# A change to a kernel

A Trainium2 kernel in Tile. Each change is traced through the code before it is run; then its result is given, and at the end why.

## The inputs

From the reference program:

~~~python
D_MODEL = 1024
BATCH = 1
SEQ = 128
DEPTH = 2
DEC_BATCH = 1
DEC_SEQ = 512
PAST_LEN = 128
GRID_W = 64
HEAD_DIM = 64
N_HEADS_NA = 8
N_HEADS_RWKV = 8
N_HEADS_DIFF = 8
D_NA = N_HEADS_NA * HEAD_DIM
D_RWKV = N_HEADS_RWKV * HEAD_DIM
D_DIFF = N_HEADS_DIFF * 2 * HEAD_DIM
NA_KH = 8
NA_KW = 16
DECAY_LORA = 64
ICL_LORA = 64
GATE_LORA = 128
P_RWKV = 3 * D_RWKV + DECAY_LORA + ICL_LORA + GATE_LORA
P_EVEN = 3 * D_NA + P_RWKV
RWKV_SPLITS = (D_RWKV, 2 * D_RWKV, 3 * D_RWKV, 3 * D_RWKV + DECAY_LORA, 3 * D_RWKV + DECAY_LORA + ICL_LORA)
D_FF = -(-(8 * D_MODEL) // (3 * 256)) * 256
N_EVEN = (DEPTH + 1) // 2
N_ODD = DEPTH // 2
Q_BLOCK = 128
ROPE_F = HEAD_DIM // 4
ROPE_BASE = 10000.0
NORM_EPS = 1e-6
GN_EPS = 64e-5
kernel_name = "hybrid_diffusion_na_rwkv7_diffattn_step"
~~~

The reference program's inputs, by name, type and shape:

~~~text
x_prompt: float32 [1, 128, 1024]
x_sample: float32 [1, 512, 1024]
c: float32 [1, 1024]
cache_na_k: float32 [1, 1, 128, 8, 64]
cache_na_v: float32 [1, 1, 128, 8, 64]
state_rwkv: float32 [1, 1, 2, 8, 64, 64]
cache_diff_k: float32 [1, 1, 128, 8, 128]
cache_diff_v: float32 [1, 1, 128, 8, 128]
c_ctx: float32 [1024]
w_ada: float32 [2, 1024, 6144]
b_ada: float32 [2, 6144]
norm_mix: float32 [2, 1024]
norm_ffn: float32 [2, 1024]
norm_final: float32 [1024]
w_in_even: float32 [1, 1024, 3328]
w_out_even: float32 [1, 1024, 1024]
na_rpb: float32 [1, 8, 15, 31]
rw_mu: float32 [1, 2, 1792]
rw_w0: float32 [1, 2, 512]
rw_w2: float32 [1, 2, 64, 512]
rw_a0: float32 [1, 2, 512]
rw_a2: float32 [1, 2, 64, 512]
rw_kk: float32 [1, 512]
rw_ka: float32 [1, 512]
rw_bonus: float32 [1, 2, 8, 64]
rw_g2: float32 [1, 128, 512]
rw_lnw: float32 [1, 512]
rw_lnb: float32 [1, 512]
w_qkv_diff: float32 [1, 1024, 3072]
w_out_diff: float32 [1, 1024, 1024]
diff_lam_q: float32 [1, 2, 64]
diff_lam_k: float32 [1, 2, 64]
diff_subln: float32 [1, 128]
ffn_w1: float32 [2, 1024, 2816]
ffn_w3: float32 [2, 1024, 2816]
ffn_w2: float32 [2, 2816, 1024]
~~~

## The kernel

This version passes the check below. Parts that the changes do not touch are left out, as marked.

~~~python
import math
from contextlib import ExitStack
import numpy as np
import concourse.bass as bass
import concourse.tile as tile
from concourse import mybir
from concourse._compat import with_exitstack
F32 = mybir.dt.float32
F32R = mybir.dt.float32r
I32 = mybir.dt.int32
AF = mybir.ActivationFunctionType
ALU = mybir.AluOpType
AX = mybir.AxisListType
PSUM = bass.MemoryType.PSUM
P = 128
D = 1024
KT = D // P
TS = 512
TP = 128
T = TS + TP
HT = T // 2
GW = 64
NFF = 22
HFF = NFF // 2
NCH = T // 64
LAST = 4
NTN = 8
NTD = 8
NWS = 3
LB = 1
LC = 1
WMAX = KT * P
NEG = -1.0e30
NORM_EPS = 1e-6
GN_EPS = 64e-5
LAM_INIT = 0.8 - 0.6 * math.exp(-0.3 * 1)
CDEC = math.exp(-0.5)
RPW = 64
NA_TILES = ((0, 2), (0, 3), (1, 3), (2, 2))
NA_KIND = (0, 1, 1, 2)
NA_COFF = (16, 0, 0, 0)
NA_MW = (256, 384, 256)
NA_MO = (0, 256, 640)
SMALL = {}
_o = 0
for _n, _w in (("norm", 40), ("bada", 96), ("mu", 28), ("w0", 8), ("a0", 8), ("kk", 4), ("ka", 4),
               ("lnw", 4), ("lnb", 4), ("bon", 8), ("c", 16), ("sub", 1)):
    SMALL[_n] = (_o, _w)
    _o += _w
NSMALL = _o
CONST = {}
# ... lines 52 to 56 left out
NCONST = _o
NKEEP = CONST["ind8"][0]
def bc(ap, pos, n):
    l = [list(x) for x in ap.ap]
    l.insert(pos, [0, n])
    return bass.AP(ap.tensor, ap.offset, l)
@with_exitstack
def tile_backbone(ctx: ExitStack, tc: tile.TileContext, I, O, stop=99):
    nc = tc.nc
    V, A, G, PE, SY = nc.vector, nc.scalar, nc.gpsimd, nc.tensor, nc.sync
    const = ctx.enter_context(tc.tile_pool(name="const", bufs=1))
    SM = ctx.enter_context(tc.tile_pool(name="SM", bufs=4))
    uid = [0]
    def nm(s):
        uid[0] += 1
        return f"{s}{uid[0]}"
    cur = {"lo": V}
    def unit(shape, dt=F32, name="u"):
        return cur["u"].tile(shape, dt, tag="u", name=nm(name))
    def tmp(shape, dt=F32, name="t", pool=None):
        return (pool or cur["t"]).tile(shape, dt, tag="t", name=nm(name))
    def dbg(name, ap):
        if name in O:
            SY.dma_start(O[name], ap)
    small = const.tile([P, NSMALL], F32, name="small")
    SY.dma_start(small, I["small"])
    cst = const.tile([P, NKEEP], F32, name="cst")
    SY.dma_start(cst, I["const"][:, 0:NKEEP])
    def sv(n):
        o, w = SMALL[n]
        return small[:, o:o + w]
    def cv(n):
        o, w = CONST[n]
        return cst[:, o:o + w] if o < NKEEP else cur["cst"][:, o - NKEEP:o - NKEEP + w]
    ident, e0, gm = cv("ident"), cv("e0"), cv("gm")
    ones32 = const.tile([P, 32], F32, name="ones32")
    G.memset(ones32, 1.0)
    ada = [const.tile([P, 48, 2], F32, name="ada0"), const.tile([P, 48, 2], F32, name="ada1")]
    gsc = const.tile([P, 4, KT, 2], F32, name="gsc")
    def ps1(pool, name="ps"):
        return pool.tile([P, 512], F32, tag="ps", name=nm(name))
    def ps2(pool, name="pp"):
        return pool.tile([P, 2, 512], F32, tag="pp", name=nm(name))
    def pair(pool, name="pr"):
        return [ps1(pool, name), ps1(pool, name)]
    def hv(ap, h):
        return ap[:, HT * h:HT * h + HT]
    cs = const.tile([P, KT, 32], F32, name="cs")
    G.memset(cs, 0.0)
    A.activation(cs[:, :, 0:2], sv("c").rearrange("p (k s) -> p k s", s=2), AF.Silu)
    def ada_chunk(l, n, pool, tp=None):
        pa = ps1(pool, "pa")
        wts = []
        for k in range(KT):
            w = tmp([P, 512], name="wa", pool=tp)
            SY.dma_start(w, I["w_ada"][l, n, :, k, :])
            wts.append(w)
        for hi in range(2):
            for g in range(4):
                k = g + 4 * hi
                PE.matmul(pa[32 * g:32 * g + 32, :], lhsT=cs[:, k, :], rhs=wts[k],
                          start=hi == 0, stop=hi == 1, skip_group_check=True)
        sb = tmp([P, 512], name="adas", pool=tp)
        A.copy(sb, pa)
        pt = ps1(pool, "pt")
        for j in range(4):
            PE.transpose(pt[:, 128 * j:128 * j + 128], sb[:, 128 * j:128 * j + 128], ident)
        V.tensor_reduce(out=ada[l][:, 4 * n:4 * n + 4, :],
                        in_=pt.rearrange("p (j g m) -> p j m g", j=4, g=4)[:, :, 0:2, :], axis=AX.X, op=ALU.add)
        b = sv("bada")[:, 48 * l + 4 * n:48 * l + 4 * n + 4]
        V.tensor_tensor(ada[l][:, 4 * n:4 * n + 4, :], ada[l][:, 4 * n:4 * n + 4, :], bc(b, 2, 2), ALU.add)
    def ada_gain(l, which):
        i = 2 * l + which
        g = sv("norm")[:, 8 * i:8 * i + 8]
        V.scalar_tensor_tensor(out=gsc[:, i], in0=ada[l][:, 24 * which + 8:24 * which + 16, :], scalar=1.0,
                               in1=bc(g, 2, 2), op0=ALU.add, op1=ALU.mult)
    def rsqrt4(pss, eps, scale, floor=None, np_=P, ng=4, pool=None):
        pool = pool or SM
        m = pool.tile([P, 160], F32, tag="rm", name=nm("rm"), bufs=1)[0:np_]
        if floor is not None:
            V.tensor_scalar_max(m, pss, floor)
        else:
            V.tensor_scalar(m, pss, scale, eps, op0=ALU.mult, op1=ALU.add)
        s = pool.tile([P, 160], F32, tag="rs", name=nm("rs"), bufs=1)[0:np_]
        V.tensor_scalar(s.bitcast(I32), m.bitcast(I32), -0.5, float(0x5F3759DF), op0=ALU.mult, op1=ALU.add)
        t = pool.tile([P, 160], F32, tag="rt", name=nm("rt"), bufs=1)[0:np_]
        for _ in range(3):
            V.tensor_tensor(t, s, s, ALU.mult)
            V.scalar_tensor_tensor(out=t, in0=t, scalar=-0.5, in1=m, op0=ALU.mult, op1=ALU.mult)
            V.scalar_tensor_tensor(out=s, in0=t, scalar=1.5, in1=s, op0=ALU.add, op1=ALU.mult)
        r4 = (tmp([P, T], name="r4").rearrange("p (a b) -> p a b", a=4) if pool is not SM else
              SM.tile([P, 4, 160], F32, tag="r4", name=nm("r4"), bufs=1))[0:np_, 0:ng]
        V.tensor_tensor(r4, bc(s, 1, ng), bc(gm[0:np_, 0:ng], 2, 160), ALU.mult)
        return r4.rearrange("p a b -> p (a b)")
    def norm_apply(xs, pr, i, shift):
        hh, hl = [], []
        for u in range(KT // 2):
            a = unit([P, 2, T], F32R, "hh")
            b = unit([P, 2, T], F32R, "hl")
            for j in range(2):
# ... lines 157 to 161 left out
                for s, (c0, c1) in enumerate(((0, TS), (TS, T))):
                    A.activation(hf[:, c0:c1], t[:, c0:c1], AF.Identity, scale=gsc[:, i, k, s:s + 1],
                                 bias=shift[:, k, s:s + 1])
                A.copy(a[:, j], hf)
                V.tensor_sub(b[:, j], hf, a[:, j])
                hh.append(a[:, j])
                hl.append(b[:, j])
        return hh, hl
    AHEAD = [0]
    fill = [None]
    class later:
        def __enter__(self):
            if fill[0] is not None:
                self.at = tc.cur_priority
                tc.cur_priority = fill[0]
        def __exit__(self, *a):
            if fill[0] is not None:
                fill[0] = tc.cur_priority
                tc.cur_priority = self.at
    def load_w(src, kn, cols):
        at = tc.cur_priority
        tc.cur_priority = max(0, at - AHEAD[0])
        raw = cur["wr"].tile([P, kn * cols], F32, tag="wr", name=nm("wr"))
        n = kn * cols
        SY.dma_start(raw[:, 0:n], src)
        wh = cur["ws"].tile([P, kn * cols], F32R, tag="wh", name=nm("wh"))
        wl = cur["ws"].tile([P, kn * cols], F32R, tag="wl", name=nm("wl"))
        A.copy(wh[:, 0:n], raw[:, 0:n])
        cur["lo"].tensor_tensor(wl[:, 0:n], raw[:, 0:n], wh[:, 0:n], ALU.subtract)
        tc.cur_priority = at
        return (wh[:, 0:n].rearrange("p (k c) -> p k c", k=kn), wl[:, 0:n].rearrange("p (k c) -> p k c", k=kn))
    def psum(tag):
        if tag in "at":
            return [cur["p"].tile([P, 512], F32, tag=tag, name=nm("ps")) for _ in range(2)]
        pr = cur["p"].tile([P, 2, 512], F32, tag=tag, name=nm("pp"))
        return [pr[:, 0], pr[:, 1]]
    def one(tag="t"):
        return cur["p"].tile([P, 512], F32, tag=tag, name=nm("ps"))
    rot = [0]
    def turn():
        rot[0] += 1
        return "sast"[rot[0] % 4]
    def proj(ws, hh, hl, pp, halves=(0, 1)):
        kn = len(hh)
        wk = [(wh[:, j, :], wl[:, j, :]) for wh, wl in ws for j in range(wh.shape[1])]
        for h in halves:
            for k, (wh, wl) in enumerate(wk):
                for wi, (wt, ht) in enumerate(((wh, hh[k]), (wh, hl[k]), (wl, hh[k]))):
                    with later():
                        PE.matmul(pp[h][:, 0:HT], lhsT=wt, rhs=ht[:, HT * h:HT * h + HT],
                                  start=k == 0 and wi == 0, stop=k == kn - 1 and wi == 2)
        return pp
    def resid(xk, pp, gate, m, halves=(0, 1), nx=None):
        for h in halves:
            for s, (c0, c1) in enumerate(((0, TS), (TS, T))):
                a, b = max(c0, HT * h), min(c1, HT * h + HT)
                if a < b:
                    V.scalar_tensor_tensor(out=xk[:, a:b], in0=pp[h][:, a - HT * h:b - HT * h], scalar=gate[:, m, s:s + 1],
                                           in1=xk[:, a:b], op0=ALU.mult, op1=ALU.add)
            if nx is not None:
                nx.add(m, h)
    def split(src):
        hs, ls = [], []
        for i, t in enumerate(src):
            if i % 2 == 0:
                a = unit([P, 2, T], F32R, "sh")
                b = unit([P, 2, T], F32R, "sl")
            A.copy(a[:, i % 2], t)
            V.tensor_sub(b[:, i % 2], t, a[:, i % 2])
            hs.append(a[:, i % 2])
            ls.append(b[:, i % 2])
        return hs, ls
    class Norm:
        def __init__(self, xs):
            self.xs, self.acc, self.n = xs, {}, {0: 0, 1: 0}
        def add(self, k, h):
            x = self.xs[k][:, HT * h:HT * h + HT]
            if self.n[h] == 0:
                self.acc[h] = cur["ac"].tile([P, HT], F32, tag="acc", name=nm("acc"))
                A.activation(self.acc[h], x, AF.Square)
            else:
                sq = tmp([P, T], name="sq")[:, 0:HT]
                A.activation(sq, x, AF.Square)
                V.tensor_tensor(self.acc[h], self.acc[h], sq, ALU.add)
            self.n[h] += 1
        def rms(self, h):
            assert self.n[h] == KT
            acc = self.acc[h]
            pss = one()
            for j in range(2):
                PE.matmul(pss[32 * j:32 * j + 32, 0:160], lhsT=ones32, rhs=acc[:, 160 * j:160 * j + 160],
                          start=True, stop=True, skip_group_check=True)
            r2 = rsqrt4(pss[0:64, 0:160], NORM_EPS, 1.0 / D, np_=64, ng=2)
            pr = one()
            PE.matmul(pr[:, 0:HT], lhsT=e0[0:64], rhs=r2, start=True, stop=True)
            return pr[:, 0:HT]
    class HNorm(Norm):
        def __init__(self, xs, i, shift):
            super().__init__(xs)
            self.i, self.shift, self.hh, self.hl = i, shift, [], []
        def done(self, h):
            pr = self.rms(h)
            c = slice(HT * h, HT * h + HT)
            for k in range(KT):
                if h == 0:
                    if k % 2 == 0:
                        a, b = unit([P, 2, T], F32R, "hh"), unit([P, 2, T], F32R, "hl")
                    self.hh.append(a[:, k % 2])
                    self.hl.append(b[:, k % 2])
                t = tmp([P, T], name="xn")[:, 0:HT]
                V.tensor_tensor(t, self.xs[k][:, c], pr, ALU.mult)
                hf = tmp([P, T], name="hf")[:, 0:HT]
                for s, (c0, c1) in enumerate(((0, TS), (TS, T))):
                    b0, b1 = max(c0, HT * h) - HT * h, min(c1, HT * h + HT) - HT * h
                    if b0 < b1:
                        A.activation(hf[:, b0:b1], t[:, b0:b1], AF.Identity, scale=gsc[:, self.i, k, s:s + 1],
                                     bias=self.shift[:, k, s:s + 1])
                A.copy(self.hh[k][:, c], hf)
                V.tensor_sub(self.hl[k][:, c], hf, self.hh[k][:, c])
    def load_x(pool=None):
        xs = []
        for u in range(KT // 2):
            x = unit([P, 2, T], name="x") if pool is None else pool.tile([P, 2, T], F32, tag="x", name=nm("x"))
            SY.dma_start(x, I["xT"][:, 2 * u:2 * u + 2, :])
            xs += [x[:, 0], x[:, 1]]
        return xs
    def sumsq(xs):
        acc = tmp([P, T], name="acc")
        for k in range(KT):
            if k == 0:
                A.activation(acc, xs[k], AF.Square)
            else:
                sq = tmp([P, T], name="sq")
                A.activation(sq, xs[k], AF.Square)
                V.tensor_tensor(acc, acc, sq, ALU.add)
        return acc
    def norm_bcast(acc, pp):
        pss = ps2(pp, "pss")
        for j in range(4):
            PE.matmul(pss[32 * j:32 * j + 32, 0, 0:160], lhsT=ones32, rhs=acc[:, 160 * j:160 * j + 160],
                      start=True, stop=True, skip_group_check=True)
        r4 = rsqrt4(pss[:, 0, 0:160], NORM_EPS, 1.0 / D)
        pr = ps2(pp, "pr")
        for h in range(2):
            PE.matmul(pr[:, h, 0:HT], lhsT=e0, rhs=r4[:, HT * h:HT * h + HT], start=True, stop=True)
        return pr
    def ffn(l, hh, hl, xs, nx):
        gate = ada[l][:, 40:48, :]
        with tc.tile_pool(name=f"xf{l}", bufs=6, reuse_waits="tile") as X:
            for half in range(2):
                gh, gl = [], []
                for f in range(HFF):
                    ft = half * HFF + f
                    p1 = proj([load_w(I["w1"][l, ft], KT, 128)], hh, hl, psum("s"))
                    p3 = proj([load_w(I["w3"][l, ft], KT, 128)], hh, hl, psum("at"[f % 2]))
                    s1 = tmp([P, T], name="s1")
                    if f % 2 == 0:
                        ga = X.tile([P, 2, T], F32R, tag="g", name=nm("gh"))
                        gb = unit([P, 2, T], F32R, "gl")
                    for h in range(2):
                        A.activation(hv(s1, h), p1[h][:, 0:HT], AF.Silu)
                        V.tensor_tensor(hv(s1, h), hv(s1, h), p3[h][:, 0:HT], ALU.mult)
                    A.copy(ga[:, f % 2], s1)
                    V.tensor_sub(gb[:, f % 2], s1, ga[:, f % 2])
                    gh.append(ga[:, f % 2])
                    gl.append(gb[:, f % 2])
                def down(m, halves):
                    w2 = I["w2"][l, half, m]
                    pm = proj([load_w(w2[:, 0:6 * P], 6, 128), load_w(w2[:, 6 * P:], HFF - 6, 128)], gh, gl, psum(turn()),
                              halves)
                    resid(xs[m], pm, gate, m, halves, nx if half == 1 else None)
                if half == 0:
                    for m in range(KT):
                        down(m, (0, 1))
            for m in range(KT - LAST):
                down(m, (0, 1))
            for h in range(2):
                for m in range(KT - LAST, KT):
                    down(m, (h,))
                nx.done(h)
    du = tc.dram_tile([4, 4, P, T], F32, name="du")
    dn = tc.dram_tile([3, 4, P, T], F32, name="dn")
    do = tc.dram_tile([8, P, T], F32, name="do")
    def rpool(st, name, bufs, **kw):
        return st.enter_context(tc.tile_pool(name=name, bufs=bufs, side="right", reuse_waits="tile", **kw))
    def lpool(st, name, bufs, **kw):
        return st.enter_context(tc.tile_pool(name=name, bufs=bufs, reuse_waits="tile", **kw))
    def prio(n):
        tc.cur_priority = n
    with tc.tile_pool(name="c0", bufs=1) as c0:
        rst = ExitStack()
        UA = rpool(rst, "UA", 8)
        cur["u"] = UA
        with ExitStack() as st:
# ... lines 356 to 359 left out
            WA = lpool(st, "WAi", 18)
# ... lines 361 to 368 left out
        cur["cst"] = c0.tile([P, NCONST - NKEEP], F32, name="cst2")
# ... lines 370 to 372 left out
        muc = c0.tile([P, 14], F32, name="muc")
        V.tensor_tensor(muc, mu[:, 0], mu[:, 1], ALU.add)
        V.tensor_scalar(muc, muc, -1.0, 1.0, op0=ALU.mult, op1=ALU.add)
        w0h = c0.tile([P, 8], F32, name="w0h")
        V.tensor_scalar_mul(w0h, sv("w0"), 0.5)
        a0h = c0.tile([P, 8], F32, name="a0h")
        V.tensor_scalar_mul(a0h, sv("a0"), 0.5)
        kac = c0.tile([P, 4], F32, name="kac")
        V.tensor_scalar(kac, sv("ka"), -1.0, 1.0, op0=ALU.mult, op1=ALU.add)
        w2a2 = c0.tile([P, 2, 512], F32, name="w2a2")
        SY.dma_start(w2a2, I["w2a2"])
        g2 = c0.tile([P, 512], F32, name="g2")
        SY.dma_start(g2, I["g2"])
        zt = c0.tile([P, T], F32, name="zt")
        G.memset(zt, 1.0)
        G.memset(zt.rearrange("p (c t) -> p c t", t=64)[:, :, 0], 0.0)
        lora = c0.tile([P, T], F32, name="lora")
        glo = c0.tile([P, T], F32, name="glo")
        lst = ExitStack()
        R = lpool(lst, "rw", 1)
        TE = lpool(lst, "TE", 4)
        TM = lpool(lst, "TM", 2)
        TG = lpool(lst, "TG", 3)
# ... lines 396 to 401 left out
        RS = rpool(rst, "RSa", 1)
        def halves(src):
            return [load_w(src[:, 512 * i:512 * i + 512], 4, 128) for i in range(2)]
        def half_proj(ws, h):
            ps = ps1(pp, "pj")
            k = 0
            for wh, wl in ws:
                for j in range(wh.shape[1]):
                    for wi, (wt, ht) in enumerate(((wh, hh[k]), (wh, hl[k]), (wl, hh[k]))):
                        with later():
                            PE.matmul(ps[:, 0:HT], lhsT=wt[:, j, :], rhs=ht[:, HT * h:HT * h + HT],
                                      start=k == 0 and wi == 0, stop=k == KT - 1 and wi == 2)
                    k += 1
            return ps
# ... lines 416 to 453 left out
        def rv_proj(i, t0, p):
            rv = tmp([P, T], name="rv")
            yield from rw_proj(t0 + p, rv)
            G.dma_start(du[i, p], rv)
        def g_proj():
            yield from rw_proj(13, glo)
            A.activation(glo, glo, AF.Tanh, scale=0.5)
            V.tensor_scalar(glo, glo, 0.5, 0.5, op0=ALU.mult, op1=ALU.add)
        def qk_proj(which, p):
            t = tmp([P, T], name="qk")
            ws = halves(I["w_in_qk"][4 * which + p])
            for h in range(2):
                A.copy(hv(t, h), half_proj(ws, h)[:, 0:HT])
                if h == 0:
                    yield 3.2
            G.dma_start(dn[which, p], t)
            if which >= 1:
                G.dma_start(O["na_kT" if which == 1 else "na_vT"][p], t[:, TS:T])
            yield 3.2
        def proj_units():
            seq = [(g_proj,), (kkrv_proj, 1), (kkrv_proj, 2), (kkrv_proj, 3)]
            seq += [(qk_proj, w, p) for p in range(4) for w in range(3)]
            for f_, *args in seq:
                yield from f_(*args)
        def run(gen):
            for _ in gen:
                pass
# ... lines 481 to 492 left out
        def c64(ap):
            return ap.rearrange("p (c t) -> p c t", t=64)
        def role(tag, shape, bufs):
            return R.tile(shape, F32, tag=tag, name=nm(tag), bufs=bufs)
        alt = [None]
        def role2(p, tag, shape, bufs):
            return R.tile(shape, F32, tag=tag, name=nm(tag), bufs=bufs)
        def cps(tag, bufs):
            return qc.tile([P, 512], F32, tag=tag, name=nm(tag), bufs=bufs)
        def rev(ap):
            l = [list(x) for x in ap.ap]
            st_, n = l[-1]
            l[-1] = [-st_, n]
            return bass.AP(ap.tensor, ap.offset + st_ * (n - 1), l)
        BXB = 3
        mk = cv("mk")
        HS = [slice(0, 64), slice(64, 128)]
        OWN = HS
        OTH = [HS[1], HS[0]]
        St = [[c0.tile([P, 2, P], F32, name=nm("S")) for _ in range(2)] for _ in range(2)]
# ... lines 513 to 515 left out
        def chunk(d, i):
            return i if d == 0 else (i + 2) % NCH
# ... lines 518 to 619 left out
        def mid(p, x):
            Am, scr2 = x["Am"], x["scr2"]
            SY.dma_start(St[0][0], I["s0"][:, p].rearrange("d k v -> k d v"))
            MT = role("MT", [P, 2, NCH, 64], 1)
            UV = {}
# ... lines 625 to 641 left out
            AXV = role("BX", [P, NCH, P], BXB)
# ... lines 643 to 657 left out
            MF = tmp([P, 2 * NCH, 32], name="MF", pool=TM)
            MTv = MT.rearrange("p h c t -> p (h c) t")
            FR = [slice(0, 32), slice(64, 96)]
            GR = [slice(32, 64), slice(96, 128)]
# ... lines 662 to 746 left out
            def gps():
                return [cps("c", 2), cps("c", 2)]
# ... lines 749 to 785 left out
        def open_b():
            rst.close()
            N = rpool(rst, "na", 1)
            TN = rpool(rst, "TN", NTN)
            TD = rpool(rst, "TD", NTD)
            qn = rpool(rst, "qn", 2, space=PSUM)
            qa = rpool(rst, "qa", 1, space=PSUM)
            return N, TN, TD, qn, qa
        def dense_b(N, TN, TD, qn, qa):
            nam = N.tile([P, 896], F32, name="nam")
            SY.dma_start(nam, I["na_mask"])
            z128 = N.tile([P, P], F32, name="z128")
            G.memset(z128, 0.0)
            def softmax_rows(sps, bm, n):
                s = tmp([P, 512], name="s", pool=TN)
                mx = SM.tile([P, 2], F32, tag="mx", name=nm("mx"), bufs=8)
                V.tensor_tensor_reduce(out=s[:, 0:n], in0=sps, in1=bm, scale=-0.125, scalar=1.0e38, op0=ALU.add,
                                       op1=ALU.min, accum_out=mx[:, 0:1])
                sm = SM.tile([P, 2], F32, tag="sm", name=nm("sm"), bufs=8)
                A.activation(s[:, 0:n], s[:, 0:n], AF.Exp, scale=-1.0, bias=mx[:, 0:1], accum_out=sm[:, 0:1])
                V.reciprocal(sm[:, 1:2], sm[:, 0:1])
                V.tensor_scalar_mul(s[:, 0:n], s[:, 0:n], sm[:, 1:2])
                return s, n
            def turn_rows(s, n):
                pt = ps1(qn, "pt")
                for i in range(n // 128):
                    PE.transpose(pt[:, 128 * i:128 * i + 128], s[:, 128 * i:128 * i + 128], ident)
                st = tmp([P, 512], name="st", pool=TN)
                A.copy(st[:, 0:n], pt[:, 0:n])
                return st
            def na_pair(p):
                q, k, vf = [N.tile([P, T], F32, tag=f"nqk{i}", name=nm("nqk"), bufs=2) for i in range(3)]
                for i, x in enumerate((q, k, vf)):
                    SY.dma_start(x, dn[i, p])
                vv = N.tile([P, 6, P], F32, tag="nv", name=nm("nv"), bufs=2)
# ... lines 821 to 827 left out
                ck = N.tile([P, P], F32, tag="nck", name=nm("nck"), bufs=2)
# ... lines 829 to 831 left out
                for hh_ in range(2):
                    h = 2 * p + hh_
                    bt = N.tile([P, 8, 48], F32, tag="bt", name=nm("bt"))
# ... lines 835 to 837 left out
                    for kd in range(3):
                        nk = NA_MW[kd]
                        bm = N.tile([P, 128 + nk], F32, tag=f"bm{kd}{hh_}", name=nm("bm"), bufs=1)
# ... lines 841 to 847 left out
                def stage_a(b):
                    out = []
                    if b < 4:
                        t0, nt = NA_TILES[b]
                        nk = 128 * nt
                    for hh_ in range(2):
                        hs = slice(64 * hh_, 64 * hh_ + 64)
                        sp = ps1(qn, "sna")
                        qs = q[hs, 128 * b:128 * b + 128]
                        if b < 4:
                            PE.matmul(sp[:, 0:128], lhsT=qs, rhs=ck[hs, :], start=True, stop=True)
                            PE.matmul(sp[:, 128:128 + nk], lhsT=qs, rhs=k[hs, 128 * t0:128 * t0 + nk], start=True, stop=True)
                            out.append(softmax_rows(sp[:, 0:128 + nk], bms[hh_][NA_KIND[b]], 128 + nk))
                        else:
                            PE.matmul(sp[:, 0:128], lhsT=qs, rhs=k[hs, TS:T], start=True, stop=True)
                            out.append(softmax_rows(sp[:, 0:128], z128, 128))
                    return out
                def stage_b(b, ss):
                    sts = [turn_rows(*x) for x in ss]
                    if b < 4:
                        t0, nt = NA_TILES[b]
                    vi = [0] + [1 + t0 + i for i in range(nt)] if b < 4 else [5]
                    po = ps1(qn, "po")
                    for i, v_ in enumerate(vi):
                        for hh_ in range(2):
                            hs = slice(64 * hh_, 64 * hh_ + 64)
                            PE.matmul(po[hs, 0:128], lhsT=vv[:, v_, hs], rhs=sts[hh_][:, 128 * i:128 * i + 128],
                                      start=i == 0, stop=i == len(vi) - 1, skip_group_check=True)
                    A.copy(ot[:, 128 * b:128 * b + 128], po[:, 0:128])
                def end():
                    SY.dma_start(do[p], ot)
                return stage_a, stage_b, end
            todo = [(0, n) for n in range(4, 12)] + [(1, n) for n in range(12)]
            prev = None
            for p in range(4):
                sa, sb, end = na_pair(p)
                for b in range(5):
                    x = sa(b)
                    if prev is not None:
                        prev[0](*prev[1:3])
                        if prev[3]:
                            prev[3]()
                    prev = (sb, b, x, end if b == 4 else None)
                    ada_chunk(*todo[5 * p + b], qa, tp=TD)
            prev[0](*prev[1:3])
            prev[3]()
        def base(p):
            return 1000000 + 100000 * p
        prio(100000)
        cur["lo"] = G
        fill[0] = 5000000
        run(proj_units())
        low, fill[0] = fill[0], None
# ... lines 901 to 924 left out
        if stop <= 3:
            return
        ada_gain(0, 1)
        ada_gain(1, 0)
        ada_gain(1, 1)
        prio(3000000)
    cur["t"] = ctx.enter_context(tc.tile_pool(name="TT", bufs=5))
    cur["wr"] = ctx.enter_context(tc.tile_pool(name="WR", bufs=2))
    cur["ws"] = ctx.enter_context(tc.tile_pool(name="WS", bufs=3))
    XP = ctx.enter_context(tc.tile_pool(name="XP", bufs=4))
    cur["u"] = ctx.enter_context(tc.tile_pool(name="U", bufs=14))
    cur["ac"] = ctx.enter_context(tc.tile_pool(name="AC", bufs=2))
    PP = ctx.enter_context(tc.tile_pool(name="PP", bufs=1, space=PSUM))
    class Bufs:
        def tile(self, shape, dt, tag, name):
            return PP.tile(shape, dt, tag=tag, name=name, bufs=2)
    cur["p"] = Bufs()
    def w_out(src, xs, gate, oh, ol):
        def go(q, halves, m, nx=None):
            pm = proj([load_w(src[m][:, 512 * q:512 * q + 512], 4, 128)], oh[4 * q:4 * q + 4], ol[4 * q:4 * q + 4],
                      psum(turn()), halves)
            resid(xs[m], pm, gate, m, halves, nx)
        return go
    AHEAD[0] = 600
    xs = load_x(XP)
    oh, ol = [], []
    for p in range(8):
        t = tmp([P, T], name="o")
        SY.dma_start(t, do[p])
        if p % 2 == 0:
            a, b = unit([P, 2, T], F32R, "sh"), unit([P, 2, T], F32R, "sl")
        A.copy(a[:, p % 2], t)
        V.tensor_sub(b[:, p % 2], t, a[:, p % 2])
        oh.append(a[:, p % 2])
        ol.append(b[:, p % 2])
    wo = w_out(I["w_out0"], xs, ada[0][:, 16:24, :], oh, ol)
    for m in range(KT):
        wo(0, (0, 1), m)
    nx = HNorm(xs, 1, ada[0][:, 24:32, :])
    for h in range(2):
        for m in range(KT):
            wo(1, (h,), m, nx)
        nx.done(h)
    hh, hl = nx.hh, nx.hl
    del oh, ol, a, b, wo
    dbg("d_x1", xs[3])
    if stop <= 4:
        return
    nx = HNorm(xs, 2, ada[1][:, 0:8, :])
    ffn(0, hh, hl, xs, nx)
    hh, hl = nx.hh, nx.hl
    dbg("d_x2", xs[3])
    if stop <= 5:
        return
    prio(4000000)
    with tc.tile_pool(name="c1", bufs=1, reuse_waits="tile") as c1, tc.tile_pool(name="VT", bufs=2, reuse_waits="tile") as VT, \
            tc.tile_pool(name="m1", bufs=2, reuse_waits="tile") as m1, \
            tc.tile_pool(name="TA", bufs=5, reuse_waits="tile") as TA:
        subs = c1.tile([P, 1], F32, name="subs")
        V.tensor_scalar_mul(subs, sv("sub"), 1.0 - LAM_INIT)
        nlam = c1.tile([P, 1], F32, name="nlam")
        rope = c1.tile([P, 2, TS], F32, name="rope")
# ... lines 987 to 991 left out
        ls = c1.tile([P, 2], F32, name="ls")
        V.tensor_reduce(out=ls, in_=lt, axis=AX.X, op=ALU.add)
# ... lines 994 to 997 left out
        def v_pair(p, tags):
            src = I["w_v1"][:, 2048 * p:2048 * p + 2048]
            ws = [load_w(src[:, 1024 * i:1024 * i + 1024], 4, 256) for i in range(2)]
            vt = VT.tile([P, 5, 256], F32, tag="v", name=nm("vt"))
            pp = None
            for i in range(5):
                if i % 2 == 0:
                    pp = one(tags)
                acc = pp[:, 256 * (i % 2):256 * (i % 2) + 256]
                for k in range(KT):
                    wh, wl = ws[k // 4]
                    for wi, (wt, ht) in enumerate(((wh, hh[k]), (wh, hl[k]), (wl, hh[k]))):
                        with later():
                            PE.matmul(acc, lhsT=ht[:, 128 * i:128 * i + 128], rhs=wt[:, k % 4, :],
                                      start=k == 0 and wi == 0, stop=k == KT - 1 and wi == 2, skip_group_check=True)
                A.copy(vt[:, i], acc)
            SY.dma_start(O["df_v"][:, 256 * p:256 * p + 256], vt[:, 4])
            return vt
        def qk_head(h, tags):
            res = []
            for which in range(2):
                pj = proj([load_w(I["w_qk1"][8 * which + h], KT, 128)], hh, hl, psum(tags[which]))
                t = tmp([P, T], name="qk")
                for hf in range(2):
                    A.activation(hv(t, hf), pj[hf][:, 0:HT], AF.Copy, scale=0.125 if which == 0 else 1.0)
                if which == 1:
                    SY.dma_start(O["df_kT"][h], t[:, TS:T])
                sw = tmp([P, TS], name="sw")
                V.stream_shuffle(out=sw, in_=t[:, 0:TS], mask=swp)
                G.tensor_tensor(sw, sw, rope[:, 1], ALU.mult)
                V.tensor_tensor(t[:, 0:TS], t[:, 0:TS], rope[:, 0], ALU.mult)
                V.tensor_tensor(t[:, 0:TS], t[:, 0:TS], sw, ALU.add)
                if which == 0:
                    qs = [m1.tile([P, T], F32R, tag=f"q{s}", name=nm("q")) for s in range(2)]
                    for s in range(2):
                        a, b = slice(64 * s, 64 * s + 64), slice(64 - 64 * s, 128 - 64 * s)
                        A.copy(qs[s][a], t[a])
                        V.tensor_sub(qs[s][b], t[a], qs[s][a])
                    res.append(qs)
                else:
                    ks = [m1.tile([P, P + T], F32R, tag=f"k{s}", name=nm("k")) for s in range(3)]
                    ck = tmp([P, P], name="ck", pool=TA)
                    SY.dma_start(ck, I["df_ckT"][h])
                    for src, c0 in ((ck, 0), (t, P)):
                        n = src.shape[-1]
                        cs_ = slice(c0, c0 + n)
                        for s in range(2):
                            a, b = slice(64 * s, 64 * s + 64), slice(64 - 64 * s, 128 - 64 * s)
                            A.copy(ks[s][a, cs_], src[a])
                            A.copy(ks[s][b, cs_], src[a])
                            V.tensor_sub(ks[2][a, cs_], src[a], ks[s][a, cs_])
                    res.append(ks)
            cvh = m1.tile([P, P], F32, tag="cvh", name=nm("cvh"))
            SY.dma_start(cvh, I["df_cv"][:, 128 * h:128 * h + 128])
            return res + [cvh]
        def attend(h, oa, ob, q, k, cvh, vt):
            od = tmp([P, T], name="od")
            fv = slice(128 * (h % 2), 128 * (h % 2) + 128)
            def stage_a(qt):
                sample = qt < 4
                n = T if sample else P
                es, sms = [], []
                for s in range(2):
                    a = slice(64 * s, 64 * s + 64)
                    qc = slice(128 * qt, 128 * qt + 128)
                    sp = cur["p"].tile([P, 2, 512], F32, tag="s", name=nm("sd"))
                    parts = ((0, 0, HT), (1, HT, HT)) if sample else ((0, P + TS, P),)
                    for bk, k0, w_ in parts:
                        PE.matmul(sp[:, bk, 0:w_], lhsT=q[s][:, qc], rhs=k[s][:, k0:k0 + w_], start=True, stop=False)
                    for bk, k0, w_ in parts:
                        PE.matmul(sp[:, bk, 0:w_], lhsT=q[s][a, qc], rhs=k[2][a, k0:k0 + w_], start=False, stop=True)
                    e = tmp([P, T], name="e", pool=TA)
                    mx = SM.tile([P, 1], F32, tag="mx", name=nm("mx"), bufs=8)
                    sm = SM.tile([P, 1], F32, tag="sm", name=nm("sm"), bufs=8)
                    if sample:
                        src = sp[:, :, 0:HT]
                        ev = e.rearrange("p (h n) -> p h n", h=2)
                    else:
                        src = sp[:, 0, 0:P]
                        ev = e[:, 0:P]
                    V.tensor_reduce(out=mx, in_=src, axis=AX.XY if sample else AX.X, op=ALU.max, negate=True)
                    A.activation(ev, src, AF.Exp, bias=mx, accum_out=sm)
                    es.append(e)
                    sms.append(sm)
                rs = TA.tile([P, 2], F32, tag="rs2", name=nm("rs"), bufs=8)
                V.reciprocal(rs[:, 0:1], sms[0])
                V.reciprocal(rs[:, 1:2], sms[1])
                V.tensor_scalar(rs[:, 1:2], rs[:, 1:2], nlam, sms[0], op0=ALU.mult, op1=ALU.mult)
                dg = TA.tile([P, P], F32, tag="dg", name=nm("dg"), bufs=3)
                G.tensor_scalar_mul(dg, ident, rs[:, 0:1])
                e = es[0]
                V.scalar_tensor_tensor(out=e[:, 0:n], in0=es[1][:, 0:n], scalar=rs[:, 1:2], in1=e[:, 0:n],
                                       op0=ALU.mult, op1=ALU.add)
                return e, dg, n
            def stage_b(qt, e, dg, n):
                at = tmp([P, T], name="at", pool=TA)
                for b0 in range(0, n // P, 4):
                    nb = min(4, n // P - b0)
                    pt = one()
                    for i in range(nb):
                        PE.matmul(pt[:, P * i:P * i + P], lhsT=e[:, P * (b0 + i):P * (b0 + i) + P], rhs=dg,
                                  start=True, stop=True)
                    A.copy(at[:, P * b0:P * (b0 + nb)], pt[:, 0:P * nb])
                return at
            def stage_c(qt, at):
                vsrc = ([cvh] + [vt[:, i, fv] for i in range(4)]) if qt < 4 else [vt[:, 4, fv]]
                po = one()
                for i, v_ in enumerate(vsrc):
                    PE.matmul(po[:, 0:P], lhsT=v_, rhs=at[:, P * i:P * i + P], start=i == 0, stop=i == len(vsrc) - 1)
                A.copy(od[:, P * qt:P * qt + P], po[:, 0:P])
# ... lines 1108 to 1113 left out
                    sb[i - LB] = stage_b(order[i - LB], *sa.pop(i - LB))
                if 0 <= i - LC < 5:
                    stage_c(order[i - LC], sb.pop(i - LC))
            sq = tmp([P, T], name="osq")
            A.activation(sq, od, AF.Square)
            pn = one()
            for j in range(4):
                PE.matmul(pn[32 * j:32 * j + 32, 0:160], lhsT=ones32, rhs=sq[:, 160 * j:160 * j + 160],
                          start=True, stop=True, skip_group_check=True)
            r4 = rsqrt4(pn[:, 0:160], NORM_EPS, 1.0 / 128.0)
            for hf in range(2):
                pr = one()
                PE.matmul(pr[:, 0:HT], lhsT=e0, rhs=hv(r4, hf), start=True, stop=True)
                V.scalar_tensor_tensor(out=hv(od, hf), in0=hv(od, hf), scalar=subs[:, 0:1], in1=pr[:, 0:HT],
                                       op0=ALU.mult, op1=ALU.mult)
                A.copy(hv(oa, hf), hv(od, hf))
                V.tensor_sub(hv(ob, hf), hv(od, hf), hv(oa, hf))
            if h == 1:
                dbg("d_od", od)
        oh, ol = [], []
        wo = w_out(I["w_out1"], xs, ada[1][:, 16:24, :], oh, ol)
        AHEAD[0] = 0
        nxt = [qk_head(0, "as"), v_pair(0, "t")]
        low = 8000000
        for h in range(8):
            qk = nxt[0]
# ... lines 1140 to 1153 left out
            if h % 2 == 0:
                a, b = unit([P, 2, T], F32R, "oh"), unit([P, 2, T], F32R, "ol")
            oh.append(a[:, h % 2])
            ol.append(b[:, h % 2])
            attend(h, oh[h], ol[h], *qk, vt)
        del hh, hl, vt, qk, nxt
        prio(low)
        AHEAD[0] = 600
        nx = HNorm(xs, 3, ada[1][:, 24:32, :])
        for h in range(2):
            for m in range(KT):
                wo(1, (h,), m, nx)
            nx.done(h)
        hh, hl = nx.hh, nx.hl
        del oh, ol, a, b
    dbg("d_x3", xs[3])
    if stop <= 6:
        return
    class Last(Norm):
        def done(self, h):
            pr = self.rms(h)
            c = slice(HT * h, HT * h + HT)
            for k in range(KT):
                y = tmp([P, T], name="y")[:, 0:HT]
                V.scalar_tensor_tensor(out=y, in0=xs[k][:, c], scalar=sv("norm")[:, 32 + k:33 + k], in1=pr,
                                       op0=ALU.mult, op1=ALU.mult)
                SY.dma_start(O["yT"][k][:, c], y)
    ffn(1, hh, hl, xs, Last(xs))
    dbg("d_x4", xs[3])
def _cm(a):
    return a.reshape(8, GW, -1).transpose(1, 0, 2).reshape(TS, -1)
def _uncm(a):
    return a.reshape(GW, 8, -1).transpose(1, 0, 2).reshape(TS, -1)
def _wpack(w, cols):
    k, n = w.shape
    return np.ascontiguousarray(w.reshape(k // P, P, n // cols, cols).transpose(2, 1, 0, 3).reshape(n // cols, P, -1))
def _vpack(w, g):
    k, n = w.shape
    w = w.reshape(KT, P, n).transpose(1, 0, 2)
    return np.concatenate([w[:, :, c:c + g].reshape(P, -1) for c in range(0, n, g)], -1)
def _vec(v):
    v = v.reshape(-1, v.shape[-1])
    return v.reshape(v.shape[0], -1, P).transpose(2, 0, 1).reshape(P, -1)
def _consts():
# ... lines 1198 to 1237 left out
    eye = np.tile(np.eye(32, dtype=f).reshape(1, -1), (P, 1))
# ... lines 1239 to 1245 left out
    def put(n, a):
        b, w = SMALL[n]
        sm[:, b:b + w] = a
# ... lines 1249 to 1291 left out
OUTS = {"yT": (KT, P, T), "na_kT": (4, P, P), "na_vT": (4, P, P), "st": (2, 8, 64, 64), "df_kT": (8, P, P), "df_v": (P, 1024)}
def unpack(r):
    y = r["yT"].reshape(D, T).T
    yp = y[TS:][None]
    ys = _uncm(y[:TS])[None]
    nk = r["na_kT"].reshape(8, 64, P).transpose(2, 0, 1)[None, None]
    nv = r["na_vT"].reshape(8, 64, P).transpose(2, 0, 1)[None, None]
    st = r["st"].transpose(0, 1, 3, 2)[None, None]
    dk = r["df_kT"].transpose(2, 0, 1)[None, None]
    dv = r["df_v"].reshape(1, 1, P, 8, P)
    return tuple(np.ascontiguousarray(a) for a in (yp, ys, nk, nv, st, dk, dv))
def kernel(**inputs):
# ... lines 1304 to 1307 left out
    arrays, I, O = {}, {}, {}
    for n, a in arrs.items():
        arrays[f"in_{n}"] = a
        I[n] = nc.dram_tensor(f"in_{n}", a.shape, mybir.dt.from_np(a.dtype), kind="ExternalInput").ap()
    for n, s in OUTS.items():
        O[n] = nc.dram_tensor(f"out_{n}", s, F32, kind="ExternalOutput").ap()
# ... lines 1314 to 1318 left out
~~~

## The check

Each version is built for the chip and then run in the instruction-level simulator with its race detector on. The run must end, and the outputs must be finite and agree with the reference within bounds. A version can fail by a data race, a semaphore race, a deadlock, NaN or inf, wrong values, a read of memory that it has not written, or a refusal by the build. The simulator fills memory that was never written with NaN and refuses most reads of bytes that still belong to an earlier tile. Tile gives a tile its slot at its first write; tiles of one tag take their slots in the order in which the code first writes them, while other ready work may be reordered; a deadlock over slots is found when the kernel is built.

## Change 1, to the kernel above

~~~diff
--- before.py
+++ after.py
@@ -23,10 +23,11 @@
 NFF = 22
 HFF = NFF // 2
 NCH = T // 64
-LAST = 4
+LAST = 3
 NTN = 8
 NTD = 8
 NWS = 3
+NADA = 12
 LB = 1
 LC = 1
 WMAX = KT * P
@@ -41,6 +42,7 @@
 NA_COFF = (16, 0, 0, 0)
 NA_MW = (256, 384, 256)
 NA_MO = (0, 256, 640)
+ADA = [(0, n) for n in range(4, 12)] + [(1, n) for n in range(12)]
 SMALL = {}
 _o = 0
 for _n, _w in (("norm", 40), ("bada", 96), ("mu", 28), ("w0", 8), ("a0", 8), ("kk", 4), ("ka", 4),
@@ -105,12 +107,12 @@
     G.memset(cs, 0.0)
     A.activation(cs[:, :, 0:2], sv("c").rearrange("p (k s) -> p k s", s=2), AF.Silu)
     def ada_chunk(l, n, pool, tp=None):
-        pa = ps1(pool, "pa")
         wts = []
         for k in range(KT):
             w = tmp([P, 512], name="wa", pool=tp)
             SY.dma_start(w, I["w_ada"][l, n, :, k, :])
             wts.append(w)
+        pa, pt = (ps1(pool, "pa"), ps1(pool, "pt")) if pool is not None else psum("s")
         for hi in range(2):
             for g in range(4):
                 k = g + 4 * hi
@@ -118,7 +120,6 @@
                           start=hi == 0, stop=hi == 1, skip_group_check=True)
         sb = tmp([P, 512], name="adas", pool=tp)
         A.copy(sb, pa)
-        pt = ps1(pool, "pt")
         for j in range(4):
             PE.transpose(pt[:, 128 * j:128 * j + 128], sb[:, 128 * j:128 * j + 128], ident)
         V.tensor_reduce(out=ada[l][:, 4 * n:4 * n + 4, :],
@@ -168,6 +169,7 @@
                 hl.append(b[:, j])
         return hh, hl
     AHEAD = [0]
+    lo_turn = [0]
     fill = [None]
     class later:
         def __enter__(self):
@@ -187,7 +189,9 @@
         wh = cur["ws"].tile([P, kn * cols], F32R, tag="wh", name=nm("wh"))
         wl = cur["ws"].tile([P, kn * cols], F32R, tag="wl", name=nm("wl"))
         A.copy(wh[:, 0:n], raw[:, 0:n])
-        cur["lo"].tensor_tensor(wl[:, 0:n], raw[:, 0:n], wh[:, 0:n], ALU.subtract)
+        eng = (V, G)[lo_turn[0] % 2] if cur.get("alt") else cur["lo"]
+        lo_turn[0] += 1
+        eng.tensor_tensor(wl[:, 0:n], raw[:, 0:n], wh[:, 0:n], ALU.subtract)
         tc.cur_priority = at
         return (wh[:, 0:n].rearrange("p (k c) -> p k c", k=kn), wl[:, 0:n].rearrange("p (k c) -> p k c", k=kn))
     def psum(tag):
@@ -240,9 +244,9 @@
                 self.acc[h] = cur["ac"].tile([P, HT], F32, tag="acc", name=nm("acc"))
                 A.activation(self.acc[h], x, AF.Square)
             else:
-                sq = tmp([P, T], name="sq")[:, 0:HT]
+                sq = tmp([P, HT], name="sq")
                 A.activation(sq, x, AF.Square)
-                V.tensor_tensor(self.acc[h], self.acc[h], sq, ALU.add)
+                (G if cur["alt"] else V).tensor_tensor(self.acc[h], self.acc[h], sq, ALU.add)
             self.n[h] += 1
         def rms(self, h):
             assert self.n[h] == KT
@@ -268,16 +272,19 @@
                         a, b = unit([P, 2, T], F32R, "hh"), unit([P, 2, T], F32R, "hl")
                     self.hh.append(a[:, k % 2])
                     self.hl.append(b[:, k % 2])
-                t = tmp([P, T], name="xn")[:, 0:HT]
+                th = tmp([P, 2, HT], name="xn")
+                t, hf = th[:, 0], th[:, 1]
                 V.tensor_tensor(t, self.xs[k][:, c], pr, ALU.mult)
-                hf = tmp([P, T], name="hf")[:, 0:HT]
                 for s, (c0, c1) in enumerate(((0, TS), (TS, T))):
                     b0, b1 = max(c0, HT * h) - HT * h, min(c1, HT * h + HT) - HT * h
                     if b0 < b1:
                         A.activation(hf[:, b0:b1], t[:, b0:b1], AF.Identity, scale=gsc[:, self.i, k, s:s + 1],
                                      bias=self.shift[:, k, s:s + 1])
-                A.copy(self.hh[k][:, c], hf)
-                V.tensor_sub(self.hl[k][:, c], hf, self.hh[k][:, c])
+                if k % 2:
+                    V.tensor_copy(self.hh[k][:, c], hf)
+                else:
+                    A.copy(self.hh[k][:, c], hf)
+                (G if k % 2 else V).tensor_tensor(self.hl[k][:, c], hf, self.hh[k][:, c], ALU.subtract)
     def load_x(pool=None):
         xs = []
         for u in range(KT // 2):
@@ -305,13 +312,15 @@
         for h in range(2):
             PE.matmul(pr[:, h, 0:HT], lhsT=e0, rhs=r4[:, HT * h:HT * h + HT], start=True, stop=True)
         return pr
-    def ffn(l, hh, hl, xs, nx):
+    def ffn(l, hh, hl, xs, nx, extra=None):
         gate = ada[l][:, 40:48, :]
         with tc.tile_pool(name=f"xf{l}", bufs=6, reuse_waits="tile") as X:
             for half in range(2):
                 gh, gl = [], []
                 for f in range(HFF):
                     ft = half * HFF + f
+                    if extra is not None:
+                        extra(ft)
                     p1 = proj([load_w(I["w1"][l, ft], KT, 128)], hh, hl, psum("s"))
                     p3 = proj([load_w(I["w3"][l, ft], KT, 128)], hh, hl, psum("at"[f % 2]))
                     s1 = tmp([P, T], name="s1")
@@ -335,10 +344,12 @@
                         down(m, (0, 1))
             for m in range(KT - LAST):
                 down(m, (0, 1))
+            cur["alt"] = True
             for h in range(2):
                 for m in range(KT - LAST, KT):
                     down(m, (h,))
                 nx.done(h)
+            cur["alt"] = False
     du = tc.dram_tile([4, 4, P, T], F32, name="du")
     dn = tc.dram_tile([3, 4, P, T], F32, name="dn")
     do = tc.dram_tile([8, P, T], F32, name="do")
@@ -877,7 +888,6 @@
                 def end():
                     SY.dma_start(do[p], ot)
                 return stage_a, stage_b, end
-            todo = [(0, n) for n in range(4, 12)] + [(1, n) for n in range(12)]
             prev = None
             for p in range(4):
                 sa, sb, end = na_pair(p)
@@ -888,7 +898,8 @@
                         if prev[3]:
                             prev[3]()
                     prev = (sb, b, x, end if b == 4 else None)
-                    ada_chunk(*todo[5 * p + b], qa, tp=TD)
+                    if 5 * p + b < NADA:
+                        ada_chunk(*ADA[5 * p + b], qa, tp=TD)
             prev[0](*prev[1:3])
             prev[3]()
         def base(p):
@@ -925,26 +936,38 @@
         if stop <= 3:
             return
         ada_gain(0, 1)
-        ada_gain(1, 0)
-        ada_gain(1, 1)
         prio(3000000)
-    cur["t"] = ctx.enter_context(tc.tile_pool(name="TT", bufs=5))
+    cur["t"] = ctx.enter_context(tc.tile_pool(name="TT", bufs=4))
     cur["wr"] = ctx.enter_context(tc.tile_pool(name="WR", bufs=2))
     cur["ws"] = ctx.enter_context(tc.tile_pool(name="WS", bufs=3))
     XP = ctx.enter_context(tc.tile_pool(name="XP", bufs=4))
     cur["u"] = ctx.enter_context(tc.tile_pool(name="U", bufs=14))
     cur["ac"] = ctx.enter_context(tc.tile_pool(name="AC", bufs=2))
+    cur["alt"] = False
     PP = ctx.enter_context(tc.tile_pool(name="PP", bufs=1, space=PSUM))
     class Bufs:
         def tile(self, shape, dt, tag, name):
             return PP.tile(shape, dt, tag=tag, name=name, bufs=2)
     cur["p"] = Bufs()
-    def w_out(src, xs, gate, oh, ol):
-        def go(q, halves, m, nx=None):
-            pm = proj([load_w(src[m][:, 512 * q:512 * q + 512], 4, 128)], oh[4 * q:4 * q + 4], ol[4 * q:4 * q + 4],
-                      psum(turn()), halves)
-            resid(xs[m], pm, gate, m, halves, nx)
-        return go
+    def w_out_tail(src, xs, gate, oh, ol, nx, name):
+        with tc.tile_pool(name=name, bufs=8, reuse_waits="tile") as wp:
+            ws = []
+            for m in range(0, KT, 2):
+                raw = cur["wr"].tile([P, KT * P], F32, tag="wr", name=nm("wr"))
+                SY.dma_start(raw.rearrange("p (m c) -> p m c", m=2), src[m:m + 2, :, 512:1024].rearrange("m p c -> p m c"))
+                wh = wp.tile([P, KT * P], F32R, tag="wb", name=nm("wh"))
+                wl = wp.tile([P, KT * P], F32R, tag="wb", name=nm("wl"))
+                A.copy(wh, raw)
+                (G if m % 4 else V).tensor_tensor(wl, raw, wh, ALU.subtract)
+                for j in range(2):
+                    ws.append([x[:, 512 * j:512 * j + 512].rearrange("p (k c) -> p k c", k=4) for x in (wh, wl)])
+            cur["alt"] = True
+            for h in range(2):
+                for m in range(KT):
+                    pm = proj([ws[m]], oh, ol, psum(turn()), (h,))
+                    resid(xs[m], pm, gate, m, (h,), nx)
+                nx.done(h)
+            cur["alt"] = False
     AHEAD[0] = 600
     xs = load_x(XP)
     oh, ol = [], []
@@ -957,21 +980,26 @@
         V.tensor_sub(b[:, p % 2], t, a[:, p % 2])
         oh.append(a[:, p % 2])
         ol.append(b[:, p % 2])
-    wo = w_out(I["w_out0"], xs, ada[0][:, 16:24, :], oh, ol)
+    gate = ada[0][:, 16:24, :]
     for m in range(KT):
-        wo(0, (0, 1), m)
+        pm = proj([load_w(I["w_out0"][m][:, 0:512], 4, 128)], oh[0:4], ol[0:4], psum(turn()))
+        resid(xs[m], pm, gate, m)
     nx = HNorm(xs, 1, ada[0][:, 24:32, :])
-    for h in range(2):
-        for m in range(KT):
-            wo(1, (h,), m, nx)
-        nx.done(h)
+    w_out_tail(I["w_out0"], xs, gate, oh[4:], ol[4:], nx, "wb0")
     hh, hl = nx.hh, nx.hl
-    del oh, ol, a, b, wo
+    del oh, ol, a, b
     dbg("d_x1", xs[3])
     if stop <= 4:
         return
     nx = HNorm(xs, 2, ada[1][:, 0:8, :])
-    ffn(0, hh, hl, xs, nx)
+    with tc.tile_pool(name="TF", bufs=9, reuse_waits="tile") as TF:
+        def more(f):
+            todo = ADA[NADA:]
+            if f % 2 == 0 and f // 2 < len(todo):
+                ada_chunk(*todo[f // 2], None, tp=TF)
+        ffn(0, hh, hl, xs, nx, more)
+        ada_gain(1, 0)
+        ada_gain(1, 1)
     hh, hl = nx.hh, nx.hl
     dbg("d_x2", xs[3])
     if stop <= 5:
@@ -1051,7 +1079,7 @@
             SY.dma_start(cvh, I["df_cv"][:, 128 * h:128 * h + 128])
             return res + [cvh]
         def attend(h, oa, ob, q, k, cvh, vt):
-            od = tmp([P, T], name="od")
+            od = TA.tile([P, T], F32, tag="od", name=nm("od"), bufs=2)
             fv = slice(128 * (h % 2), 128 * (h % 2) + 128)
             def stage_a(qt):
                 sample = qt < 4
@@ -1114,12 +1142,13 @@
                     sb[i - LB] = stage_b(order[i - LB], *sa.pop(i - LB))
                 if 0 <= i - LC < 5:
                     stage_c(order[i - LC], sb.pop(i - LC))
-            sq = tmp([P, T], name="osq")
-            A.activation(sq, od, AF.Square)
             pn = one()
-            for j in range(4):
-                PE.matmul(pn[32 * j:32 * j + 32, 0:160], lhsT=ones32, rhs=sq[:, 160 * j:160 * j + 160],
-                          start=True, stop=True, skip_group_check=True)
+            for hf in range(2):
+                sq = TA.tile([P, HT], F32, tag="osq", name=nm("osq"), bufs=1)
+                A.activation(sq, hv(od, hf), AF.Square)
+                for j in range(2):
+                    PE.matmul(pn[64 * hf + 32 * j:64 * hf + 32 * j + 32, 0:160], lhsT=ones32, rhs=sq[:, 160 * j:160 * j + 160],
+                              start=True, stop=True, skip_group_check=True)
             r4 = rsqrt4(pn[:, 0:160], NORM_EPS, 1.0 / 128.0)
             for hf in range(2):
                 pr = one()
@@ -1131,7 +1160,6 @@
             if h == 1:
                 dbg("d_od", od)
         oh, ol = [], []
-        wo = w_out(I["w_out1"], xs, ada[1][:, 16:24, :], oh, ol)
         AHEAD[0] = 0
         nxt = [qk_head(0, "as"), v_pair(0, "t")]
         low = 8000000
@@ -1157,15 +1185,12 @@
             ol.append(b[:, h % 2])
             attend(h, oh[h], ol[h], *qk, vt)
         del hh, hl, vt, qk, nxt
-        prio(low)
-        AHEAD[0] = 600
-        nx = HNorm(xs, 3, ada[1][:, 24:32, :])
-        for h in range(2):
-            for m in range(KT):
-                wo(1, (h,), m, nx)
-            nx.done(h)
-        hh, hl = nx.hh, nx.hl
-        del oh, ol, a, b
+    prio(low)
+    AHEAD[0] = 600
+    nx = HNorm(xs, 3, ada[1][:, 24:32, :])
+    w_out_tail(I["w_out1"], xs, ada[1][:, 16:24, :], oh[4:], ol[4:], nx, "wb1")
+    hh, hl = nx.hh, nx.hl
+    del oh, ol, a, b
     dbg("d_x3", xs[3])
     if stop <= 6:
         return
@@ -1174,7 +1199,7 @@
             pr = self.rms(h)
             c = slice(HT * h, HT * h + HT)
             for k in range(KT):
-                y = tmp([P, T], name="y")[:, 0:HT]
+                y = tmp([P, HT], name="y")
                 V.scalar_tensor_tensor(out=y, in0=xs[k][:, c], scalar=sv("norm")[:, 32 + k:33 + k], in1=pr,
                                        op0=ALU.mult, op1=ALU.mult)
                 SY.dma_start(O["yT"][k][:, c], y)
~~~

### Trace

1. The hunks, in order.
- `LAST` 4→3; new `NADA = 12` and the module list `ADA` (20 chunks).
- `ada_chunk`: the weight loads move before the PSUM allocation. `pa, pt` come from `psum("s")` when `pool` is None.
- `load_w`: the low part alternates V and G when `cur["alt"]` is set.
- `Norm.add`: `sq` is [P, HT] and the add may run on G.
- `HNorm.done`: one `th` [P,2,HT] holds `t` and `hf`. Odd k copies on V and subtracts on G.
- `ffn`: `extra` hook, and `alt` is set around the last rows.
- `dense_b`: only 12 chunks are computed there.
- `ada_gain(1, 0)` and `ada_gain(1, 1)` leave their place. TT goes from 5 to 4 buffers.
- `w_out` becomes `w_out_tail` with a pool of 8 `wb` tiles.
- Layer 0 `ffn` runs inside pool `TF` (9) with `more`; both gains follow it.
- `attend`: `od` and `osq` move to `TA`. The layer 1 output tail moves after the `c1` block. `Last` uses [P, HT].

2. Chunk coverage. `ADA` has 8 entries (0,4..11), then 12 entries (1,0..11). The first 12 are (0,4..11) and (1,0..3). A chunk n writes `ada[l][:, 4 * n:4 * n + 4, :]`, so `dense_b` fills `ada[1]` columns 0..15. `ADA[12:]` is (1,4..11), 8 chunks. `more(f)` gets ft = 0..21; even ft 0, 2, ..., 14 give indices 0..7, and ft 16 gives 8, which is not below 8. All 8 are emitted, filling columns 16..47.

3. PSUM of the new chunks. `psum("s")` gives one [P,2,512] tile: `pr[:, 0]` is `pa` and `pr[:, 1]` is `pt`, 2 KiB each, so one bank each. The four groups of `pa` go to partitions 0, 32, 64, 96. The Trainium skill (PSUM page) gives the zero region as bank × written quadrants, so group g's start clears only its own quadrant. The transposes write the other bank. The tile's last read, the `V.tensor_reduce`, is traced before the next "s" user and depends on nothing later. This closes.

4. `TF` slots. A chunk takes 8 `wa` tiles and one `adas`, 9 in all against 9 buffers of 2048 bytes. The second chunk's first `wa` waits for the matmuls of the first, which depend on nothing later. No cycle.

5. Space during layer 0 `ffn`, per partition: U 14×5120 = 71680; XP 20480; TT 4×2560 = 10240; WR 8192; WS 6×4096 = 24576; AC 2560; xf0 30720; TF 18432. The sum is 186880. Const and SM: `small` 884, `ada` 768, `gsc` 256, `cs` 1024, `ones32` 128, the norm temporaries 1920+2560, plus `cst` of a few hundred columns. That is roughly 10 KiB more, against about 208 KiB usable (212992 bytes). The margin exceeds 5 KiB. No refusal is visible.

6. `w_out_tail`. m = 0, 2, 4, 6 takes two `wb` tiles each, 8 against 8. The DMA source `src[m:m + 2, :, 512:1024]` becomes [P,2,512] and matches `raw` as (m c) with c = 512. For j = 1 the slice 512:1024 belongs to row block m+1, so `ws[m]` is a two-element list that `for wh, wl in ws` unpacks. `oh[4:]` has 4 entries, equal to `wh.shape[1]`. k runs 0..3, start at 0 and stop at `kn - 1` = 3. Indices agree.

7. Engines. G's new operands are `xs`-free: `acc`, `sq`, `hf`, `hh`, `raw`, `wh` are all in SBUF. The PSUM operand `pr` in `done` is still read by V, and `resid` stays on V. GpSimd touches no PSUM. `cur["alt"]` is set False before the first `Norm.add`, and `load_w` uses `.get`, so earlier calls are safe.

8. `LAST = 3`: m 0..4 run both halves, m 5..7 run one half at a time. `nx.n[h]` reaches 5 + 3 = 8 = KT before `done(h)`. The assert holds for h = 0 and h = 1.

9. The moved gains. `ada_gain(l, which)` writes `gsc[:, i]` with `i = 2 * l + which`; `ada_gain(1, 0)` writes `gsc[:, 2]` from `ada[1]` columns 8..15. Who reads index 2, and when? `nx = HNorm(xs, 2, ada[1][:, 0:8, :])` is handed to `ffn(0, hh, hl, xs, nx, more)`. Inside `ffn`, after m = 5..7 of h = 0, `nx.done(h)` is called. It issues `A.activation(hf[:, b0:b1], t[:, b0:b1], AF.Identity, scale=gsc[:, self.i, k, s:s + 1], ...)`: at k = 0, h = 0, s = 0 it reads `gsc[:, 2, 0, 0:1]`. The call `ada_gain(1, 0)` stands after `ffn(0, ...)` returns.

10. Can scheduling repair this? Tile derives dependences from the traced order, so the later write is a write after read and waits for the activation. Could another line write `gsc[:, 2]` earlier? Its old call stood between `ada_gain(0, 1)` and `prio(3000000)` and is removed; no printed line fills or memsets `gsc`. The shift is sound: chunks (1,0) and (1,1) are done by `dense_b`. Only the scale is missing, for all 16 (k, s) pairs. `gsc` lies in the `const` pool, which is opened first and stays open, so its bytes belong to no earlier tile and hold the fill NaN.

11. The other late gain: `ada_gain(1, 1)` writes `gsc[:, 3]` from columns 32..39. Its reader, `HNorm(xs, 3, ...)`, runs in the layer 1 tail, after it. This one closes.

12. `attend`: hf = 0 writes `pn` partitions 0..63 from its 320 columns, hf = 1 writes 64..127. The same four quadrants are covered. `osq` with one buffer serialises but does not cycle. `od` has two buffers in `TA`, which opens around all of `attend`.

13. Weighing. One fault is found, certain on every schedule: the layer 1 first norm takes its per-partition scale from `gsc[:, 2]`, which has no earlier writer. No build refusal or slot cycle is seen before it. The read of unwritten bytes comes first. The forecast is a read of memory never written, with NaN as the alternative way it may be reported.

Verdict before the run: it reads memory that it has not written, or goes out of bounds (chance of passing: 3 in 100).

### Result

The version read memory that it had not written, or went out of bounds.

~~~text
RuntimeError: Attempt to read data for sbuf tensor gsc_69 (id: 11) accessed memory that's uninitialized
~~~

## Trying a fix

Step 9 found this: the tensor `gsc_69` in the message is the tile `gsc`, whose index 2 is read unwritten. The repair must write it before `ffn(0, ...)`. The old place, beside `ada_gain(0, 1)`, serves, since `dense_b` computes columns 8..15. `ada_gain(1, 1)` correctly stays late.

~~~diff
--- before.py
+++ after.py
@@ -937,4 +937,5 @@
             return
         ada_gain(0, 1)
+        ada_gain(1, 0)
         prio(3000000)
     cur["t"] = ctx.enter_context(tc.tile_pool(name="TT", bufs=4))
@@ -999,5 +1000,4 @@
                 ada_chunk(*todo[f // 2], None, tp=TF)
         ffn(0, hh, hl, xs, nx, more)
-        ada_gain(1, 0)
         ada_gain(1, 1)
     hh, hl = nx.hh, nx.hl
~~~

`gsc[:, 2]` is now written from chunks (1,2) and (1,3) before `nx.done` reads it, while index 3 is still written after chunks (1,8) and (1,9) and before the layer 1 tail. No tile or byte is added. The version had already been built, so slots and space are likely sound. A remaining risk is a value fault or race later in the run, in `w_out_tail` or the split `osq`, which the first failure hid. Chance of passing: 90 in 100.

The patched version passed the check.

The run confirms that an earlier `ada_gain(1, 0)` suffices; the patched version was not run on a chip. It is a cure, and gives up only the later place of that gain. "The repair must write it before `ffn(0, ...)`" is too strict: any place traced after chunks (1,2) and (1,3) in `dense_b` and before the call `nx.done(h)` with h = 0 inside `ffn` would do, such as in `more`. No run tested the other hunks alone, so none is proven by itself.

## Why change 1 failed

The rule that decides the case is that a write must precede its read in traced order. It comes from the code and the result: Tile can make a write that is traced later wait for the read, but it cannot move the value in front of it. Before the change, both gains were traced inside the `c0` block, ahead of every `HNorm`, and that protected the read. No chip run was made; by the code it would scale by whatever bytes `gsc[:, 2]` held, so wrong results are to be expected there too.

The trace in hindsight. The forecast was right, and by the true cause. Steps 9 and 10 decided it and hold: one followed `nx.done(h)` into `ffn`, the other found no other writer. Recounted: 8 late chunks at even ft 0 to 14, columns 16..47; the space sum of 186880 bytes; 5 + 3 = 8 for `LAST = 3`; 16 (k, s) pairs. The result confirms the read of unwritten bytes as the first failure. The pass of the patched version shows that no slot cycle, space refusal or second fault that the check can see stood in the rest of the change. Two points touched left-out lines: step 10 could search only the printed lines for another writer, and the message closes that gap; the size of `cst` in step 5 was an estimate with a wide margin.

To carry over. When a computation is moved later in a kernel, find every reader of its output, including those inside a callee that receives an object such as `nx`, and check that the writer is traced before the read inside that call.
